# A change to a kernel

A Trainium2 kernel in raw Bass. Each change is traced through the code before it is run; then its result is given, and at the end why.

## The inputs

From the reference program:

~~~python
D_MODEL = 1024
BATCH = 1
SEQ = 1024
DEPTH = 1
DEC_BATCH = 8
DEC_SEQ = 4
PAST_LEN = 2048
PAGE_SIZE = 128
H_A = 8
DH_A = 64
W_A = H_A * DH_A
Q_BLOCK = 128
H_B = 8
DH_B = 64
W_B = H_B * DH_B
DECAY_LORA = 64
AAA_LORA = 64
GATE_LORA = 128
GN_EPS = 64e-5
N_GROUPS = 4
EXPERTS_PER_GROUP = 8
N_EXPERTS = N_GROUPS * EXPERTS_PER_GROUP
TOP_K_IN_GROUP = 2
D_EXPERT = 256
ROUTE_BLOCK = 256
NORM_EPS = 1e-6
FOX_COLS = 3 * W_A + H_A
RW_COLS = 3 * W_B + DECAY_LORA + AAA_LORA + GATE_LORA
GATE_COLS = 2 * D_MODEL
IN_COLS = FOX_COLS + RW_COLS + GATE_COLS
FOX_SPLITS = (W_A, 2 * W_A, 3 * W_A)
RW_SPLITS = (W_B, 2 * W_B, 3 * W_B, 3 * W_B + DECAY_LORA, 3 * W_B + DECAY_LORA + AAA_LORA)
kernel_name = "fox_rwkv7_hier_moe_step"
~~~

The reference program's inputs, by name, type and shape:

~~~text
x_prompt: float32 [1, 1024, 1024]
x_sample: float32 [8, 4, 1024]
cache_k: float32 [1, 160, 128, 8, 64]
cache_v: float32 [1, 160, 128, 8, 64]
cache_logf: float32 [1, 160, 128, 8]
page_table: int32 [8, 16]
state_wkv: float32 [1, 8, 8, 64, 64]
state_shift: float32 [1, 8, 1792]
norm_mix: float32 [1, 1024]
w_in: float32 [1, 1024, 5384]
b_f: float32 [1, 8]
mu_rw: float32 [1, 1792]
w0: float32 [1, 512]
w2: float32 [1, 64, 512]
a0: float32 [1, 512]
a2: float32 [1, 64, 512]
g2: float32 [1, 128, 512]
k_k: float32 [1, 512]
k_a: float32 [1, 512]
r_k: float32 [1, 8, 64]
lnx_w: float32 [1, 512]
lnx_b: float32 [1, 512]
p_a: float32 [1, 512, 1024]
p_b: float32 [1, 512, 1024]
w_o: float32 [1, 1024, 1024]
norm_ffn: float32 [1, 1024]
w_grp: float32 [1, 1024, 4]
w_exp: float32 [1, 1024, 32]
we_gate: float32 [1, 32, 1024, 256]
we_up: float32 [1, 32, 1024, 256]
we_down: float32 [1, 32, 256, 1024]
norm_final: float32 [1024]
~~~

## The kernel

This version passes the check below. Parts that the changes do not touch are left out, as marked.

~~~python
from contextlib import ExitStack, contextmanager
from itertools import accumulate
import numpy as np
import concourse.bass as bass
from concourse import mybir
P = 128
D = 1024
KD = D // P
SEQ, NB, TS = 1024, 8, 4
NS = NB * TS
NT = SEQ + NS
TT = SEQ // P
NTT = TT + 1
H, DH, W = 8, 64, 512
HP = H // 2
PAST, PAGE = 2048, 128
# ... lines 17 to 28 left out
SUB = 32
# ... lines 30 to 32 left out
FRONT_GATES = 4
# ... lines 34 to 102 left out
        self.sem, self.n = sem, 0
# ... lines 104 to 111 left out
def build(nc, a, upto=99):
    with ExitStack() as ctx:
        e = Shared()
        e.nc, e.a, e.ctx = nc, a, ctx
        e.sems, spare = {}, []
        def sem(name):
            if name not in e.sems:
                e.sems[name] = spare.pop() if spare else nc.alloc_semaphore(name=name)
            return e.sems[name]
        e.sem = sem
        e.sb = lambda name, shape, dt=F32: ctx.enter_context(nc.sbuf_tensor(name, shape, dt))
# ... lines 123 to 130 left out
        e.ones = e.sb("ones", [P, SEQ])
# ... lines 132 to 145 left out
        e.lf_d = dram("lf_rows", (H, NB * PAST))
# ... lines 147 to 151 left out
        e.xnT = rows[:, 0:KD * NT].rearrange("p (k n) -> p k n", k=KD)
# ... lines 153 to 155 left out
        for n, stage in enumerate(STAGES):
            if n <= upto:
                stage(e)
            if n + 1 < len(STAGES):
                done = list(e.sems.values())
                e.sems.clear()
                spare.extend(nc.alloc_semaphore(name=f"stage{n + 1}_{x}") for x in range(SEMAPHORES[n + 1]))
# ... lines 163 to 166 left out
        sb = lambda name, shape, dt=F32: ctx.enter_context(e.nc.sbuf_tensor(name, shape, dt))
# ... lines 168 to 181 left out
SLOT = 8
BG = 4
CHUNKS = NPG // 2
SLOTS = [x for _g in range(NB // BG) for x in ([("keys", _g, _n) for _n in range(CHUNKS)] + [("first", _g, 0)]
# ... lines 186 to 192 stand in the diff
    vec_loaded, const_loaded, table_loaded = sem("vec_loaded"), sem("const_loaded"), sem("table_loaded")
    x_loaded = [sem(f"x_loaded{k}") for k in range(KD)]
    w_loaded = [sem(f"qk_w_loaded{b}") for b in range(4)]
    wf_loaded, wv_loaded, spilled = sem("wf_loaded"), sem("wv_loaded"), sem("xn_spilled")
    ones_set, masks_set = sem("ones_set"), sem("masks_set")
# ... lines 198 to 206 stand in the diff
    ck_loaded = [sem(f"ck_loaded{b}") for b in range(2)]
    scored, biased, exped = sem("fox_scored"), sem("fox_biased"), sem("fox_exped")
    turned_lo, turned_hi, kept_lo, kept_hi = (sem("fox_turned_lo"), sem("fox_turned_hi"), sem("fox_kept_lo"),
                                              sem("fox_kept_hi"))
    mixed, out_done = sem("fox_mixed"), sem("fox_out")
    index_set, qs_zero, qs_ready = sem("index_set"), sem("qs_zero"), sem("qs_ready")
    column_loaded, lf_loaded, lf_scaled, lf_stored = (sem("column_loaded"), sem("lf_loaded"), sem("lf_scaled"),
                                                      sem("lf_stored"))
# ... lines 215 to 219 left out
    with memory(e) as (sb, ps), nc.Block() as block:
        qk, v_tok = sb("qk", [P, 2 * HP, NT]), sb("v_tok", [P, NTT, W])
        work = sb("fox_work", [P, 11456])
        wf = sb("wf", [P, KD, NS])
        table, index = sb("table", [P, NB * NPG], I32), sb("page_index", [P, NB * NPG], I32)
        column, rms = sb("page_column", [P, 1], I32), sb("rms", [P, 2, NTT])
        gates = sb("gates", [P, PAST])
        qs = sb("qs", [P, NB, HP, NS])
# ... lines 228 to 233 stand in the diff
        spare = v_tok[:].rearrange("p t n -> p (t n)")
# ... lines 235 to 240 stand in the diff
        wv = work[:, 0:KD * W].rearrange("p (k n) -> p k n", k=KD)
        k_tok = work[:, 4096:5120].rearrange("p (b n) -> p b n", b=2)
        fs = prob_d[:, 0:NT]
        z, ex, logfT = (work[0:H, 8192 + x * NT:8192 + (x + 1) * NT] for x in range(3))
        logf_tok = work[:, 11360:11432].rearrange("p (t h) -> p t h", t=NTT)
        prob = work[:, 0:4096].rearrange("p (u s n) -> p u s n", u=2, s=2)
        probT = work[:, 4096:6144].rearrange("p (s k n) -> p s k n", s=2, k=TT)
        ckb = work[:, 6144:10240].rearrange("p (b s n) -> p b s n", b=2, s=2)
        o_sb, ck_new = work[:, 10848:11360], work[:, 10560:10560 + TS]
        stat = work[:, 10820:10836].rearrange("p (u s x) -> p u s x", u=2, s=2)
        over_xn = e.xnT.rearrange("p k n -> p (k n)")[:, 0:PAGES_OVER_XN * W].rearrange("p (i n) -> p i n", n=W)
        sets = fa[:, 0:3], fb[:, 0:3]
        score = [fa[:, 2 * s:2 * s + 2].rearrange("p b n -> p (b n)") for s in range(2)]
        pt_lo, pt_hi, op, side = fb[:, 0], fb[:, 1], fb[:, 2, 0:P], fb[:, 2, 2 * P:4 * P]
        dec = fb[:, 3]
        size = lambda t: min(P, NT - t * P)
        half = lambda s: slice(64 * s, 64 * s + 64)
        his = lambda u: sum(UNITS_A[x][1] >= 4 for x in range(u))
        early = [(e.oaT.rearrange("p h n -> p (h n)")[:, NT:NT + 6 * W].rearrange("p (i n) -> p i n", n=W), 6),
                 (probT_d[:].rearrange("p k n -> p (k n)")[:, 0:4 * W].rearrange("p (i n) -> p i n", n=W), 4),
                 (prob_d[:, PAST + NS - 2 * W:].rearrange("p (i n) -> p i n", n=W), 2)]
# ... lines 262 to 288 left out
        def load_gates(eng, g):
            for b in range(BG):
                at = (g * BG + b) * PAST
                eng.dma_start(gates[32 * b:32 * b + 32, :], e.lf_d[:, at:at + PAST].unsqueeze(1).to_broadcast([H, TS, PAST])
                              ).then_inc(gates_loaded, 16)
        def slots_of(u):
            double = (TT + 1, 2 * TT + 1)
# ... lines 296 to 300 left out
        def _(sp):
            sp.dma_start(w[:, 0], a["w_in"][0]).then_inc(w_loaded[0], 16)
            for k in range(1, KD, 2):
                sp.dma_start(xg[:, k], a["xT"][k]).then_inc(x_loaded[k], 16)
            for j in range(1, 4):
# ... lines 306 to 312 stand in the diff
                    sp.dma_start(wv, a["w_v"]).then_inc(wv_loaded, 16)
                    sp.dma_start(e.xn_d, e.xnT).then_inc(spilled, 16)
            def load_page(i):
                n = sp.value_load(table[0:1, entry(i):entry(i) + 1], min_val=0, max_val=a["cache_v"].shape[0] - 1)
                if i >= FIRST_RING:
                    sp.wait_ge(pages_used, freed_by(i))
                src = (a["cache_kT"][ds(n, 1)].squeeze(0) if is_key(i)
                       else a["cache_v"][ds(n, 1)].rearrange("n p h d -> p (n h d)"))
                sp.dma_start(place(i), src).then_inc(even_loaded[i // SLOT % SLOT], 16)
            sp.wait_ge(lf_scaled, 1)
            sp.dma_start(e.lf_d.rearrange("h (p t) -> p h t", t=PAGE), lf).then_inc(lf_stored, 16)
            sp.wait_ge(table_loaded, 16)
            for i in range(0, PAGES_KEPT, 2):
# ... lines 326 to 332 stand in the diff
                n, at = size(t), slice(t * P, t * P + size(t))
                sp.wait_ge(k_kept, t + 1)
                sp.dma_start(a["k_out"][at, :], k_tok[0:n, t % 2]).then_inc(k_stored[t % 2], 16)
# ... lines 336 to 342 left out
                sp.wait_ge(v_kept, t + 1)
                sp.dma_start(a["v_out"][at, :], v_tok[0:n, t]).then_inc(stored, 16)
# ... lines 345 to 347 left out
            sp.wait_ge(logf_kept, 1)
            sp.dma_start(a["logf_out"][0:SEQ, :].rearrange("(t p) h -> p t h", p=P), logf_tok[:, 0:TT, :]).then_inc(stored, 16)
            sp.dma_start(a["logf_out"][SEQ:NT, :], logf_tok[0:NS, TT, :]).then_inc(stored, 16)
# ... lines 351 to 362 left out
            for b, used in ((0, 30), (1, 30), (2, 31), (3, 31)):
                sp.wait_ge(pages_used, used)
                sp.dma_start(e.xnT[:, 2 * b:2 * b + 2], e.xn_d[:, 2 * b:2 * b + 2]).then_inc(e.xn_back[b], 16)
        @block.gpsimd
        def _(pool):
# ... lines 368 to 382 left out
            pool.indirect_dma_start(out=lf.rearrange("p h t -> p (h t)"), out_offset=None,
# ... lines 384 to 388 left out
            pool.tensor_scalar(index[:], table[:], float(PAGE), e.c("token")[:, 0:1], ALU.mult, ALU.add).then_inc(index_set, 1)
            pool.memset(qs[:], 0.0).then_inc(qs_zero, 1)
            pool.wait_ge(lf_loaded, 16)
            pool.tensor_scalar(lf, lf, 8.0, None, ALU.mult).then_inc(lf_scaled, 1)
# ... lines 393 to 399 stand in the diff
            pool.wait_ge(v_made, NTT)
            pool.wait_ge(spilled, 16)
            for i in range(PAGES_KEPT + EARLY_PAGES + 1, FIRST_RING, 2):
# ... lines 403 to 410 left out
        def _(pe):
            ident = e.c("ident")
            def project(j, src, ks):
                for k in ks:
                    if j == 0:
                        if k and k % 2 == 0:
# ... lines 417 to 424 stand in the diff
                return mm
            pe.wait_ge(w_loaded[0], 16)
            project(0, xg, range(KD)).then_inc(made, 1)
            pe.wait_ge(sq_added, KD)
            pe.wait_ge(ones_set, 1)
            for t in range(NTT):
                mm = pe.matmul(fa[0:size(t), 1, 500 + t:501 + t], acc[:, t * P:t * P + size(t)], e.ones[:, 0:1],
                               start=True, stop=True)
            mm.then_inc(sums_made, 1)
            pe.wait_ge(w_loaded[1], 16)
            project(1, xg, range(4))
            pe.wait_ge(spread_set, 1)
            pe.wait_ge(const_loaded, 16)
            for t in range(NTT):
                n = size(t)
                out = (fa[:, 3], fb[:, 3])[t // 4][:, t % 4 * P:t % 4 * P + n] if t < TT else fa[:, 0, 480:480 + n]
# ... lines 441 to 475 stand in the diff
                for p in range(HP):
# ... lines 477 to 493 stand in the diff
                q, at = 32 * (b % BG), SEQ + b * TS
                mm = pe.matmul(fa[q:q + 32, 1, b // BG * TS:(b // BG + 1) * TS], e.c("spread")[0:H, :], logfT[:, at:at + TS],
# ... lines 496 to 504 stand in the diff
                    pe.wait_ge(logf_kept, 1)
                    pe.wait_ge(v_kept, NTT)
                    pe.wait_ge(masks_set, 1)
# ... lines 508 to 510 left out
                for c in range(0, n, 512):
                    m = min(512, n - c)
                    for s in range(2):
                        pe.matmul(score[s][:, c:c + m], qk[half(s), p, t * P:(t + 1) * P], qk[half(s), HP + p, c:c + m],
# ... lines 515 to 517 left out
            def turn_probs(u, s):
# ... lines 519 to 524 left out
                for k in range(min(t + 1, 4)):
                    mm = pe.transpose(pt_lo[:, k * P:(k + 1) * P], prob[:, u % 2, s, k * P:(k + 1) * P], ident)
# ... lines 527 to 578 left out
            def keys(g, n):
                x = page_slot(g, "keys", n)
                if n == 0:
                    if g:
                        pe.wait_ge(d_out, g)
                    else:
                        pe.wait_ge(k_kept, NTT)
                        pe.wait_ge(qs_ready, 2 * HP)
# ... lines 587 to 645 left out
        def _(act):
# ... lines 647 to 658 left out
                    act.activation(xg[:, k], xg[:, k], ACT.Copy, scale=e.v("norm_mix")[:, k:k + 1]).then_inc(xg_act, 1)
            act.wait_ge(sums_made, 1)
            act.activation(std[:, 0:TT], fa[:, 1, 500:500 + TT], ACT.Sqrt, scale=1.0 / D, bias=e.eps[:, 0:1])
            act.activation(std[0:NS, TT:NTT], fa[0:NS, 1, 500 + TT:501 + TT], ACT.Sqrt, scale=1.0 / D,
# ... lines 663 to 683 stand in the diff
                n, at = (t + 1) * P, (2 * p + s) * TT + t
                act.wait_ge(biased, 2 * u + s + 1)
                act.activation(prob[:, u % 2, s, 0:n], prob[:, u % 2, s, 0:n], ACT.Exp, scale=-1.0,
                               bias=stat[:, u % 2, s, 0:1], accum_out=e.sums[:, at:at + 1]).then_inc(exped, 1)
            def keep_low(u, s):
# ... lines 689 to 692 left out
                act.copy(probT[:, s, 0:n], pt_lo[:, 0:n * P].rearrange("p (k n) -> p k n", n=P)).then_inc(kept_lo, 1)
# ... lines 694 to 697 left out
            for u in range(NU):
# ... lines 699 to 705 left out
                act.copy(e.oaT[:, p, t * P:(t + 1) * P], op).then_inc(out_done, 1)
                if u % TT == 1 and 1 <= u // TT < HP - 1:
                    p = u // TT + 1
                    act.wait_ge(biased, 2 * TT * (p - 1))
# ... lines 710 to 717 left out
        def _(dve):
            dve.memset(e.ones[:], 1.0).then_inc(ones_set, 1)
# ... lines 720 to 735 left out
            dve.tensor_copy(e.identb[:], e.c("ident"))
            dve.tensor_copy(e.causalb[:], e.c("causal")).then_inc(masks_set, 1)
            dve.wait_ge(std_ready, 1)
            st.done(dve.reciprocal(rstd[:, 0:TT], std[:, 0:TT]))
            st.done(dve.reciprocal(rstd[0:NS, TT:NTT], std[0:NS, TT:NTT]))
            st.settle(dve)
            dve.tensor_copy(spread[:, 0:TT], rstd[:, 0:TT].unsqueeze(2).to_broadcast([P, TT, P]))
            dve.tensor_copy(spread[0:NS, TT], rstd[0:NS, TT:NTT].to_broadcast([NS, P])).then_inc(spread_set, 1)
            dve.wait_ge(rs_turned, 1)
            dve.tensor_copy(rb[:, 512:1024], fb[:, 3])
            dve.tensor_copy(rb[:, SEQ:NT], fa[:, 0, 480:480 + NS]).then_inc(rb_dve, 1)
            dve.wait_ge(rb_act, 1)
            dve.wait_ge(rb_dve, 1)
            thirds = lambda x: x.rearrange("p (c n) -> p c n", c=3)
            def keep_raw(j):
                dve.wait_ge(made, j + 1)
                dve.tensor_tensor(thirds(qk[:, j]), sets[j][:, :, 0:N3], thirds(rb), ALU.mult).then_inc(qk_dve, 1)
            keep_raw(0)
            for k in range(KD):
# ... lines 755 to 771 stand in the diff
                    dve.wait_ge(k_stored[t % 2], 16 * (t // 2))
                dve.tensor_copy(k_tok[0:size(t), t % 2], fb[0:size(t), t % 3]).then_inc(k_kept, 1)
            def sum_gates(g, c):
# ... lines 775 to 777 left out
                else:
                    dve.wait_ge(gates_summed, g * CHUNKS + c)
                dve.tensor_tensor_scan(gates[:, at], e.ones[:, 0:2 * P], gates[:, at], gates[:, at.start - 1:at.start] if c else 0.0,
# ... lines 781 to 794 stand in the diff
            keep_keys(2)
            dve.wait_ge(logf_turned, 1)
            dve.tensor_copy(logf_tok[:, 0:TT, :], fa[:, 0, 0:TT * H].rearrange("p (t h) -> p t h", t=TT))
            dve.tensor_copy(logf_tok[0:NS, TT, :], fa[0:NS, 0, TT * H:NTT * H])
            dve.tensor_scalar(lf_new[:], fa[:, 1, 0:2 * TS].rearrange("p (g t) -> p g t", g=2), 8.0, None,
                              ALU.mult).then_inc(logf_kept, 1)
            for t in range(3, NTT):
                keep_keys(t)
            def bias(u, s):
                p, t = UNITS_A[u]
                n = (t + 1) * P
                if u % TT == 0 and s == 0:
# ... lines 807 to 822 left out
            def keep_sample(g, c):
                dve.wait_ge(side_made, prob_side(g, c) + 1)
                if c < CHUNKS:
                    dve.tensor_copy(probT_d[:, 2 * c:2 * c + 2], side.rearrange("p (j n) -> p j n", j=2)).then_inc(side_kept, 1)
                else:
                    dve.tensor_copy(probT_d[0:NS, NPG], side[0:NS, 0:P]).then_inc(side_kept, 1)
# ... lines 829 to 892 left out
def stage_rwkv_front(e):
    nc, a, sem = e.nc, e.a, e.sem
# ... lines 895 to 904 left out
    made, kept, combined, pooled = sem("rw_made"), sem("rw_kept"), sem("rw_combined"), sem("rw_pooled")
    s_made, t_made, t4_again = sem("rw_s_made"), sem("rw_t_made"), sem("rw_t4_again")
# ... lines 907 to 919 left out
    PAIRS = [(HP + p, p) for p in range(HP)] + [(8, 9), (10, 11)] + [(14 + 2 * g, 15 + 2 * g) for g in range(FRONT_GATES // 2)]
    N_KEPT = len(PAIRS) - FRONT_GATES // 2
    HN, QN = NT // 2, NT // 4
    PLAIN = 4
    P1, P2, P6, P7, P5, P3, P4 = range(7)
    made_of = lambda q, i: PLAIN + 7 * q + i + 1
# ... lines 926 to 928 left out
    with memory(e) as (sb, ps), nc.Block() as block:
# ... lines 930 to 947 left out
        a11, a12, a21, a22 = (w[:, x, 4 * y:4 * y + 4] for x in range(2) for y in range(2))
        s1, s2 = (e.ones[:, x * W:(x + 1) * W].rearrange("p (k n) -> p k n", k=4) for x in range(2))
        s4 = e.sample[:].rearrange("p x n -> p (x n)")[:, 0:W].rearrange("p (k n) -> p k n", k=4)
        s3 = a21
        x11, x12, x21, x22 = (e.xnT[:, 4 * x:4 * x + 4, y * HN:(y + 1) * HN] for x in range(2) for y in range(2))
        t1x, t2x, t3x = x12, four(e.oaT[:, 0:2]), four(e.oaT[:, 2:4])
# ... lines 954 to 956 left out
        def result(q, x, h):
            row = e.u[:, PAIRS[q][x]] if q < N_KEPT else (t1s[0], t0)[x][:]
            return halves(row[:, h * HN:(h + 1) * HN])
        def bank_of(q, i):
            return pp[(PLAIN + 7 * q + i) % 2][:, :, 0:QN]
        @block.sync
        def _(sp):
            quads = [(a11, 0, 0), (a12, 0, 1), (a21, 1, 0), (a22, 1, 1)]
            def load_quad(q, x):
                to, j, y = quads[x]
                sp.dma_start(to, a["w_in"][8 + PAIRS[q][j]][:, 4 * y:4 * y + 4]).then_inc(quad_loaded[x], 16)
# ... lines 968 to 996 left out
            def store_gates(q):
                g = q - N_KEPT
                sp.wait_ge(pooled, 3 * q + 3)
                sp.dma_start(e.gate_d[2 * g + 1, :, HN:NT], t0[:, HN:NT]).then_inc(gate_stored[1], 16)
                sp.wait_ge(combined, 4 * q + 3)
                sp.dma_start(e.gate_d[2 * g], t1s[0][:]).then_inc(gate_stored[0], 16)
                if q + 1 < len(PAIRS):
                    sp.wait_ge(made, made_of(q, P4))
                    load_quad(q + 1, 3)
                sp.wait_ge(combined, 4 * q + 4)
                sp.dma_start(e.gate_d[2 * g + 1, :, 0:HN], t0[:, 0:HN]).then_inc(gate_stored[1], 16)
            for q in range(1, len(PAIRS)):
                sp.wait_ge(made, made_of(q - 1, P1))
                sp.wait_ge(s_made, 4 * q - 1)
                load_quad(q, 0)
                sp.wait_ge(made, made_of(q - 1, P2))
                sp.wait_ge(s_made, 4 * q)
# ... lines 1014 to 1016 left out
                sp.wait_ge(made, made_of(q - 1, P7))
                load_quad(q, 2)
                if q <= N_KEPT:
                    sp.wait_ge(made, made_of(q - 1, P4))
# ... lines 1021 to 1026 left out
            sp.wait_ge(made, made_of(len(PAIRS) - 1, P5))
            sp.dma_start(x12, e.xn_d[:, 0:4, HN:NT]).then_inc(x_back, 16)
# ... lines 1029 to 1038 left out
        def _(pool):
            pool.wait_ge(loaded_sums, 16 * H)
            for p in range(HP):
                pool.tensor_tensor(e.oaT[:, p, 0:SEQ], e.oaT[:, p, 0:SEQ], e.obT[:, p, 0:SEQ], ALU.mult).then_inc(divided, 1)
            def weight_sums(q):
                if q:
                    pool.wait_ge(made, made_of(q - 1, P4))
                else:
                    pool.wait_ge(made, 2)
                for x in range(2, 4):
                    pool.wait_ge(quad_loaded[x], 16 * (q + 1))
                pool.tensor_tensor(s1, a21, a22, ALU.add).then_inc(s_made, 1)
                pool.wait_ge(quad_loaded[0], 16 * (q + 1))
                pool.wait_ge(s_made, 4 * q + 1)
                pool.tensor_tensor(s2, s1, a11, ALU.subtract).then_inc(s_made, 1)
                pool.tensor_tensor(s3, a11, a21, ALU.subtract).then_inc(s_made, 1)
                pool.wait_ge(quad_loaded[1], 16 * (q + 1))
                pool.wait_ge(s_made, 4 * q + 3)
                pool.tensor_tensor(s4, a12, s2, ALU.subtract).then_inc(s_made, 1)
            def token_sum_again(at):
                for y in range(2):
                    pool.tensor_tensor(at[y], x21[:, 2 * y:2 * y + 2], t2x[:, 2 * y:2 * y + 2], ALU.subtract).then_inc(t4_again, 1)
            for q in range(len(PAIRS)):
                weight_sums(q)
                u12, u21, u22 = result(q, 0, 1), result(q, 1, 0), result(q, 1, 1)
                pool.wait_ge(kept, PLAIN + 4 * q + 3)
                pool.tensor_tensor(u12, u12, u21, ALU.add).then_inc(pooled, 1)
                if q == 5:
                    pool.wait_ge(pair_done, 3)
                    pool.wait_ge(t_made, 4)
# ... lines 1069 to 1076 left out
                pool.tensor_tensor(u12, u12, u22, ALU.add).then_inc(pooled, 1)
                pool.tensor_tensor(u22, u22, u21, ALU.add).then_inc(pooled, 1)
            pool.wait_ge(made, made_of(len(PAIRS) - 1, P5))
            pool.memset(e.ones[:, 0:P], 1.0)
        @block.tensor
        def _(pe):
# ... lines 1083 to 1127 left out
            for u in range(PLAIN):
                n, half = divmod(u, 2)
# ... lines 1130 to 1142 left out
                mm.then_inc(made, 1)
            def half_product(q, i, weights, tokens):
                out = bank_of(q, i)
                for k in range(4):
                    rhs = tokens[k // 2][:, k % 2] if isinstance(tokens, list) else tokens[:, k]
                    for c in range(2):
                        mm = pe.matmul(out[:, c], weights[:, k, :], rhs[:, c * QN:(c + 1) * QN], start=(k == 0), stop=(k == 3))
                mm.then_inc(made, 1)
                beside(time_of(q, i))
            for q in range(len(PAIRS)):
# ... lines 1153 to 1164 left out
                pe.wait_ge(s_made, 4 * q + 2)
                pe.wait_ge(t_made, 2)
                pe.wait_ge(kept, PLAIN + 4 * q + 2)
                half_product(q, P6, s2, t2x)
                pe.wait_ge(s_made, 4 * q + 3)
                pe.wait_ge(combined, 4 * q + 1)
                half_product(q, P7, s3, t3x)
                pe.wait_ge(t_made, 3)
                pe.wait_ge(kept, PLAIN + 4 * q + 3)
                half_product(q, P5, s1, t1x)
                pe.wait_ge(s_made, 4 * q + 4)
# ... lines 1176 to 1179 left out
                if q < 5:
                    pe.wait_ge(t_made, 4)
# ... lines 1182 to 1250 left out
        def _(dve):
# ... lines 1252 to 1259 left out
            def combine(t):
                nonlocal joined
                while joined < 4 * len(PAIRS):
# ... lines 1263 to 1266 left out
                    u11, u12, u21 = result(q, 0, 0), result(q, 0, 1), result(q, 1, 0)
# ... lines 1268 to 1303 left out
            spare = e.alpha[:, HP - 1], e.beta[:, HP - 1]
# ... lines 1305 to 1392 left out
def stage_rwkv_scan(e):
    nc, a, sem = e.nc, e.a, e.sem
# ... lines 1395 to 1399 left out
    w_loaded = [sem(f"gate_w_loaded{b}") for b in range(2)]
# ... lines 1401 to 1406 left out
    with memory(e) as (sb, ps), nc.Block() as block:
        two = lambda name: sb(name, [P, 2, HP, C])
        rt, mt, tt = sb("rt", [P, 2, 2, 2, 2, C]), two("mt"), two("tt")
        tok = sb("tokens", [P, 2, 2, 3, 2, C])
# ... lines 1411 to 1416 left out
        blocks, spare = sb("t_blocks_sb", [P, SUB, SUB]), sb("t_spare", [P, SUB // 2, SUB])
# ... lines 1418 to 1460 left out
        def _(pool):
# ... lines 1462 to 1478 left out
            def load_ring(c):
# ... lines 1480 to 1486 left out
                for kind in range(2):
                    for x, b, _ in quarters:
                        at, col = slice(64 * x + SUB * b, 64 * x + SUB * b + SUB), slice(SUB * b, SUB * b + SUB)
# ... lines 1490 to 1502 left out
        def _(pe):
            ident = e.c("ident")
# ... lines 1505 to 1534 left out
            def tokens(c):
# ... lines 1536 to 1678 left out
        def _(dve):
# ... lines 1680 to 1682 left out
            def solve(g):
# ... lines 1684 to 1695 left out
                for y in range(2):
                    if y:
                        dve.wait_ge(turned_stored, 128 * g + 64)
                    half = blocks[:, :, y * SUB // 2:(y + 1) * SUB // 2].rearrange("p i j -> p j i")
# ... lines 1700 to 1761 left out
def stage_mix(e):
    nc, a, sem = e.nc, e.a, e.sem
# ... lines 1764 to 1771 left out
    e.select = e.mix_mem.enter_context(nc.sbuf_tensor("select", [P, NS], F32))
# ... lines 1773 to 1782 left out
    picks_set, parts_made, parts_kept, parts_summed = (sem("mix_picks_set"), sem("mix_parts_made"), sem("mix_parts_kept"),
                                                        sem("mix_parts_summed"))
    g_loaded = [sem(f"mix_gate_loaded{b}") for b in range(2)]
    made, gated, summed, used = sem("mix_made"), sem("mix_gated"), sem("mix_summed"), sem("mix_used")
# ... lines 1787 to 1792 left out
    uv_masked, o_made, o_kept, s_made, s_added = (sem("rs_uv_masked"), sem("rs_o_made"), sem("rs_o_kept"), sem("rs_s_made"),
# ... lines 1794 to 1796 left out
    NBK, HN = 3, SEQ // 2
    with memory(e) as (sb, ps), nc.Block() as block:
# ... lines 1799 to 1809 left out
        spare = e.xnT.rearrange("p k n -> p (k n)")
# ... lines 1811 to 1877 left out
        def _(pe):
# ... lines 1879 to 1903 left out
            ident = e.c("ident")
# ... lines 1905 to 1957 left out
            def fold(h):
# ... lines 1959 to 1965 left out
                for k in range(KD):
                    half = feature_half(k % 2)
# ... lines 1968 to 2125 left out
            st.then(dve, dve.tensor_tensor(e.select[:], e.c("ident")[:, 0:NS], e.c("ident")[:, NS:2 * NS], ALU.add))
            st.then(dve, dve.tensor_tensor(e.select[:], e.select[:], e.c("ident")[:, 2 * NS:3 * NS], ALU.add))
            dve.tensor_tensor(e.select[:], e.select[:], e.c("ident")[:, 3 * NS:4 * NS], ALU.add).then_inc(picks_set, 1)
            dve.tensor_tensor(e.pick[:], e.c("ident")[:, 0:GE], e.c("ident")[:, 64:64 + GE], ALU.add).then_inc(picks_set, 1)
# ... lines 2130 to 2180 left out
    (at, P) for at in range(FIN_ROWS * (GR - 1), NT, P))
# ... lines 2182 to 2184 left out
def stage_experts(e):
    nc, a, sem = e.nc, e.a, e.sem
# ... lines 2187 to 2190 left out
    N3 = NT // 3
    NPAIR, NPROD, NADD, LOADED = TT // 2, 7, 12, 1
    RANK_AFTER = (1, 1)
    size = lambda t: P if t else NS
    half = KD // 2
# ... lines 2196 to 2202 left out
    r_exp_in, r_exped, m_ready, ranked = sem("r_exp_in"), sem("r_exped"), sem("r_m_ready"), sem("r_ranked")
# ... lines 2204 to 2236 left out
        spare = e.obT[:].rearrange("p h n -> p (h n)")
# ... lines 2238 to 2601 left out
            def result(t):
                pe.wait_ge(aT_ready, t + 1)
                after(pe, y_ready, t)
                for u in sorted({u for _, _, u in PIECES[t % 3]}):
                    after(pe, wd_loaded[u], 16 * (t // 3 + (u >= LOADED)))
                down(pe, t % 2, PIECES[t % 3], made_y)
# ... lines 2608 to 2927 left out
SEMAPHORES = (100, 45, 45, 49, 95)
# ... lines 2929 to 2940 left out
    wf = np.zeros((KD, P, NS), np.float32)
# ... lines 2942 to 2946 left out
        at = VEC_AT[name][0]
# ... lines 2948 to 2996 left out
    fp, fs = split(o["logf_out"], H)
# ... lines 2998 to 3004 left out
~~~

## The check

Each version is built for the chip and then run in the instruction-level simulator with its race detector on. The run must end, and the outputs must be finite and agree with the reference within bounds. A version can fail by a data race, a semaphore race, a deadlock, NaN or inf, wrong values, a read of memory that it has not written, or a refusal by the build. The simulator fills memory that was never written with NaN and refuses most reads of bytes that still belong to an earlier tile.

## Change 1, to the kernel above

~~~diff
--- before.py
+++ after.py
@@ -186,7 +186,11 @@
                                               + [("values", _g, _n) for _n in range(CHUNKS)])]
 def stage_fox(e):
     nc, a, sem = e.nc, e.a, e.sem
-    N3 = NT // 3
+    N3, HN, QN = NT // 3, NT // 2, NT // 4
+    PAIRS, RAW = ((2, 3), (4, 5), (6, 7)), 2
+    P1, P2, P6, P7, P5, P3, P4 = range(7)
+    made_of = lambda q, i: RAW + 7 * q + i + 1
+    ALL_MADE = RAW + 7 * len(PAIRS)
     st = e.steps["dve"]
     UNITS_A = [(p, t) for p in range(HP) for t in TILE_ORDER]
     NU = len(UNITS_A)
@@ -198,9 +202,11 @@
     squared, sq_added, xg_act, xg_dve = sem("x_squared"), sem("x_sq_added"), sem("xg_act"), sem("xg_dve")
     sums_made, std_ready, spread_set, rs_turned = sem("x_sums"), sem("x_std"), sem("rs_spread"), sem("rs_turned")
     rb_act, rb_dve, xn_ready = sem("rb_act"), sem("rb_dve"), sem("xn_ready")
-    made, qk_act, qk_dve = sem("qk_made"), sem("qk_act"), sem("qk_dve")
-    f_made, f_kept, z_made, z_ready, m_ready = sem("f_made"), sem("f_kept"), sem("z_made"), sem("z_ready"), sem("f_m")
-    exp_ready, ln_ready, logf_ready = sem("f_exp"), sem("f_ln"), sem("logf_ready")
+    made, qk_act, qk_dve, qk_pool = sem("qk_made"), sem("qk_act"), sem("qk_dve"), sem("qk_pool")
+    s_made, t_made, t1_made, select_set = sem("qk_s_made"), sem("qk_t_made"), sem("qk_t1_made"), sem("v_select_set")
+    parts_made, parts_kept = sem("v_parts_made"), sem("v_parts_kept")
+    forgets_step = sem("forgets_step")
+    F_MADE, F_KEPT, Z_MADE, Z_READY, M_READY, EXP_READY, LN_READY, LOGF_READY = range(1, 9)
     c_ready, c_stored, logf_turned, logf_kept = sem("c_ready"), sem("c_stored"), sem("logf_turned"), sem("logf_kept")
     v_made, v_kept, k_turned, k_kept = sem("v_made"), sem("v_kept"), sem("k_turned"), sem("k_kept")
     k_stored, stored = [sem(f"k_stored{b}") for b in range(2)], sem("fox_stored")
@@ -228,6 +234,7 @@
         prob_d, probT_d = sb("dec_prob", [P, PAST + NS]), sb("dec_probT", [P, NPG + 1, P])
         stat_d, lf_new = sb("dec_stat", [P, 16]), sb("lf_new", [P, 2, TS])
         kept_pages = sb("pages", [P, PAGES_KEPT, W])
+        select = sb("v_select", [P, NS])
         fa, fb = ps("fox_a", [P, 4, 512]), ps("fox_b", [P, 4, 512])
         w = e.oaT.rearrange("p h n -> p (h n)")[:, 0:4 * KD * P].rearrange("p (b k n) -> p b k n", b=4, k=KD)
         xg = work[:, 0:KD * NT].rearrange("p (k n) -> p k n", k=KD)
@@ -235,6 +242,21 @@
         sq = spare[:, 0:2 * NT].rearrange("p (b n) -> p b n", b=2)
         acc, rb = spare[:, 2 * NT:3 * NT], spare[:, 3 * NT:4 * NT]
         first_raw = rb
+        quads_of = lambda v: v.rearrange("p (k n) -> p k n", k=4)
+        x11, x12, x21, x22 = (e.xnT[:, 4 * x:4 * x + 4, y * HN:(y + 1) * HN] for x in range(2) for y in range(2))
+        t3x, t2x = (quads_of(spare[:, x * 4 * HN:(x + 1) * 4 * HN]) for x in range(2))
+        t1x = quads_of(work[:, KD * NT:KD * NT + 4 * HN])
+        t4x = quads_of(probT_d[:].rearrange("p k n -> p (k n)")[:, 0:4 * HN])
+        s1, s2, s4 = (quads_of(work[:, 4096 + x * W:4096 + (x + 1) * W]) for x in range(3))
+        def quads(q):
+            at = PAIRS[q][0] % 4
+            return [w[:, at + x, 4 * y:4 * y + 4] for x in range(2) for y in range(2)]
+        def result(q, x, h):
+            return qk[:, PAIRS[q][x], h * HN:(h + 1) * HN].rearrange("p (c n) -> p c n", c=2)
+        def bank_of(q, i):
+            n = 7 * q + i
+            return (fb, fa)[n % 2 if n else 1][:, 0:2, 0:QN]
+        v_parts = work[:, 10848:11360]
         spread = prob_d[:, 0:NTT * P].rearrange("p (t n) -> p t n", t=NTT)
         std, rstd = rms[:, 0], rms[:, 1]
         lf = probT_d[:, 0:H]
@@ -306,7 +328,11 @@
                 sp.dma_start(w[:, j], a["w_in"][j]).then_inc(w_loaded[j], 16)
             sp.dma_start(wf[:], a["w_f"]).then_inc(wf_loaded, 16)
             for j in range(4, 2 * HP):
-                sp.wait_ge(made, j - 3)
+                if j < 6:
+                    sp.wait_ge(made, j - 3)
+                else:
+                    sp.wait_ge(s_made, 4)
+                    sp.wait_ge(made, made_of(0, P4))
                 sp.dma_start(w[:, j % 4], a["w_in"][j]).then_inc(w_loaded[j % 4], 16)
                 if j == 5:
                     sp.wait_ge(xn_ready, KD)
@@ -326,7 +352,7 @@
                 load_page(i)
             sp.wait_ge(lf_stored, 16)
             load_gates(sp, 0)
-            sp.wait_ge(made, 2 * HP)
+            sp.wait_ge(made, ALL_MADE)
             for i in range(PAGES_KEPT, PAGES_KEPT + EARLY_PAGES, 2):
                 load_page(i)
             for t in range(NTT):
@@ -393,7 +419,36 @@
             pool.wait_ge(index_set, 1)
             for i in range(1, PAGES_KEPT, 2):
                 load_page(i)
-            pool.wait_ge(made, 2 * HP)
+            pool.tensor_tensor(select[:], e.c("ident")[:, 0:NS], e.c("ident")[:, NS:2 * NS], ALU.add).then_inc(select_set, 1)
+            for x in range(2, 4):
+                pool.wait_ge(select_set, x - 1)
+                pool.tensor_tensor(select[:], select[:], e.c("ident")[:, x * NS:(x + 1) * NS], ALU.add).then_inc(select_set, 1)
+            for q in range(len(PAIRS)):
+                a11, a12, a21, a22 = quads(q)
+                u12, u21, u22 = result(q, 0, 1), result(q, 1, 0), result(q, 1, 1)
+                for j in PAIRS[q]:
+                    pool.wait_ge(w_loaded[j % 4], 16 * (j // 4 + 1))
+                if q:
+                    pool.wait_ge(made, made_of(q - 1, P4))
+                else:
+                    pool.wait_ge(xn_ready, 6)
+                pool.tensor_tensor(s1, a21, a22, ALU.add).then_inc(s_made, 1)
+                pool.wait_ge(s_made, 4 * q + 1)
+                pool.tensor_tensor(s2, s1, a11, ALU.subtract).then_inc(s_made, 1)
+                pool.tensor_tensor(a21, a11, a21, ALU.subtract).then_inc(s_made, 1)
+                if q == 0:
+                    pool.wait_ge(xn_ready, KD)
+                    pool.tensor_tensor(t1x, x12, x11, ALU.subtract).then_inc(t1_made, 1)
+                pool.wait_ge(s_made, 4 * q + 3)
+                pool.tensor_tensor(s4, a12, s2, ALU.subtract).then_inc(s_made, 1)
+                pool.wait_ge(qk_act, 4 * q + 3)
+                pool.tensor_tensor(u12, u12, u21, ALU.add).then_inc(qk_pool, 1)
+                pool.wait_ge(qk_act, 4 * q + 4)
+                pool.wait_ge(qk_dve, RAW + 4 * q + 2)
+                pool.wait_ge(qk_pool, 3 * q + 1)
+                pool.tensor_tensor(u12, u12, u22, ALU.add).then_inc(qk_pool, 1)
+                pool.tensor_tensor(u22, u22, u21, ALU.add).then_inc(qk_pool, 1)
+            pool.wait_ge(made, ALL_MADE)
             pool.wait_ge(lf_stored, 16)
             for i in range(PAGES_KEPT + 1, PAGES_KEPT + EARLY_PAGES, 2):
                 load_page(i)
@@ -417,8 +472,6 @@
                             pe.wait_ge(xg_act, k // 2)
                         else:
                             pe.wait_ge(xg_dve, (k + 3) // 2 if k else 1)
-                    if j == 2:
-                        pe.wait_ge(xn_ready, k + 1)
                     for c in range(3):
                         mm = pe.matmul(sets[j % 2][:, c, 0:N3], w[:, j % 4, k, :], src[:, k, c * N3:(c + 1) * N3],
                                        start=(k == 0), stop=(k == KD - 1))
@@ -441,35 +494,84 @@
                 mm = pe.transpose(out, spread[0:n, t], ident[0:n, 0:n])
             mm.then_inc(rs_turned, 1)
             project(1, xg, range(4, KD)).then_inc(made, 1)
-            for j in range(2, 2 * HP):
-                pe.wait_ge(w_loaded[j % 4], 16 * (j // 4 + 1))
-                pe.wait_ge(qk_dve, j - 1)
-                if j >= 4:
-                    pe.wait_ge(qk_act, j - 3)
-                project(j, e.xnT, range(KD)).then_inc(made, 1)
-            pe.wait_ge(wf_loaded, 16)
-            pe.wait_ge(qk_dve, 2 * HP - 1)
-            pe.wait_ge(qk_act, 2 * HP - 3)
-            for k0 in (0, 4):
-                for c in range(3):
-                    for q in range(4):
-                        mm = pe.matmul(fa[32 * q:32 * q + 32, c, 0:N3], wf[:, k0 + q, :], e.xnT[:, k0 + q, c * N3:(c + 1) * N3],
-                                       start=(k0 == 0), stop=(k0 == 4))
-            mm.then_inc(f_made, 1)
+            def half_product(q, i, weights, tokens):
+                out = bank_of(q, i)
+                for k in range(4):
+                    for c in range(2):
+                        mm = pe.matmul(out[:, c], weights[:, k, :], tokens[:, k, c * QN:(c + 1) * QN], start=(k == 0), stop=(k == 3))
+                mm.then_inc(made, 1)
+            def forgets():
+                pe.wait_ge(wf_loaded, 16)
+                pe.wait_ge(xn_ready, KD)
+                pe.wait_ge(qk_dve, RAW)
+                for k0 in (0, 4):
+                    for c in range(3):
+                        for q in range(4):
+                            mm = pe.matmul(fb[32 * q:32 * q + 32, c, 0:N3], wf[:, k0 + q, :],
+                                           e.xnT[:, k0 + q, c * N3:(c + 1) * N3], start=(k0 == 0), stop=(k0 == 4))
+                mm.then_inc(forgets_step, 1)
+            for q in range(len(PAIRS)):
+                a11, a12, a21, a22 = quads(q)
+                for j in PAIRS[q]:
+                    pe.wait_ge(w_loaded[j % 4], 16 * (j // 4 + 1))
+                if q:
+                    pe.wait_ge(qk_dve, RAW + 4 * q - 1)
+                else:
+                    pe.wait_ge(qk_dve, 1)
+                    pe.wait_ge(xn_ready, 4)
+                half_product(q, P1, a11, x11)
+                if q:
+                    pe.wait_ge(qk_dve, RAW + 4 * q)
+                else:
+                    forgets()
+                    pe.wait_ge(qk_act, 2)
+                half_product(q, P2, a12, x21)
+                pe.wait_ge(s_made, 4 * q + 2)
+                pe.wait_ge(t_made, 2)
+                if q:
+                    pe.wait_ge(qk_act, 4 * q + 2)
+                else:
+                    pe.wait_ge(forgets_step, F_KEPT)
+                half_product(q, P6, s2, t2x)
+                pe.wait_ge(s_made, 4 * q + 3)
+                pe.wait_ge(qk_dve, RAW + 4 * q + 1)
+                half_product(q, P7, a21, t3x)
+                pe.wait_ge(t1_made, 1)
+                pe.wait_ge(qk_act, 4 * q + 3)
+                half_product(q, P5, s1, t1x)
+                pe.wait_ge(s_made, 4 * q + 4)
+                pe.wait_ge(qk_dve, RAW + 4 * q + 2)
+                half_product(q, P3, s4, x22)
+                pe.wait_ge(t_made, 3)
+                pe.wait_ge(qk_act, 4 * q + 4)
+                half_product(q, P4, a22, t4x)
             def values_of(t):
                 if t == 0:
                     pe.wait_ge(wv_loaded, 16)
                 if t >= 2:
                     pe.wait_ge(v_kept, t - 1)
                 n = size(t)
+                if t == TT:
+                    pe.wait_ge(v_kept, t)
+                    pe.wait_ge(select_set, 3)
+                    pe.wait_ge(parts_kept, 1)
+                    pe.matmul(fb[0:n, 3], select[:], v_parts, start=True, stop=True).then_inc(v_made, 1)
+                    return
                 for k in range(KD):
                     mm = pe.matmul((fa[0:n, 3], fb[0:n, 3])[t % 2], e.xnT[:, k, t * P:t * P + n], wv[:, k, :],
                                    start=(k == 0), stop=(k == KD - 1))
                 mm.then_inc(v_made, 1)
+            def sampled_values():
+                pe.wait_ge(v_kept, TT - 1)
+                for k0 in (0, 4):
+                    for q in range(4):
+                        mm = pe.matmul(fa[32 * q:32 * q + 32, 3], e.xnT[:, k0 + q, SEQ:NT], wv[:, k0 + q, :],
+                                       start=(k0 == 0), stop=(k0 == 4))
+                mm.then_inc(parts_made, 1)
             def turn_keys(t):
                 if t == 0:
-                    pe.wait_ge(qk_dve, 2 * HP)
-                    pe.wait_ge(qk_act, 2 * HP - 2)
+                    pe.wait_ge(qk_dve, RAW + 4 * len(PAIRS))
+                    pe.wait_ge(qk_pool, 3 * len(PAIRS))
                 if t >= 3:
                     pe.wait_ge(k_kept, t - 2)
                 n = size(t)
@@ -477,17 +579,17 @@
                     mm = pe.transpose(fb[0:n, t % 3, p * P:(p + 1) * P], qk[:, HP + p, t * P:t * P + n], ident)
                 mm.then_inc(k_turned, 1)
             values_of(0)
-            pe.wait_ge(f_kept, 1)
+            pe.wait_ge(qk_dve, RAW + 4 * len(PAIRS) - 1)
             for c in range(3):
                 mm = pe.matmul(fa[0:H, c, 0:N3], e.c("gather8"), fs[:, c * N3:(c + 1) * N3], start=True, stop=True)
-            mm.then_inc(z_made, 1)
+            mm.then_inc(forgets_step, 1)
             values_of(1)
             turn_keys(0)
             values_of(2)
             turn_keys(1)
             turn_keys(2)
             values_of(3)
-            pe.wait_ge(logf_ready, 1)
+            pe.wait_ge(forgets_step, LOGF_READY)
             for t in range(NTT):
                 pe.transpose(fa[0:size(t), 0, t * H:(t + 1) * H], logfT[:, t * P:t * P + size(t)], ident[0:H, 0:H])
             for b in range(NB):
@@ -496,9 +598,14 @@
                                start=True, stop=True)
             mm.then_inc(logf_turned, 1)
             for t in range(4, NTT):
-                values_of(t)
-                turn_keys(t - 1)
-            turn_keys(NTT - 1)
+                if t == TT:
+                    sampled_values()
+                    turn_keys(t - 1)
+                    turn_keys(t)
+                    values_of(t)
+                else:
+                    values_of(t)
+                    turn_keys(t - 1)
             def scores(u):
                 p, t = UNITS_A[u]
                 if u == 0:
@@ -663,21 +770,31 @@
                            bias=e.eps[0:NS, 0:1]).then_inc(std_ready, 1)
             act.wait_ge(rs_turned, 1)
             act.copy(rb[:, 0:512], fa[:, 3]).then_inc(rb_act, 1)
-            for j in range(2, 2 * HP):
-                act.wait_ge(made, j + 1)
-                act.copy(qk[:, j, 0:2 * N3].rearrange("p (c n) -> p c n", c=2), sets[j % 2][:, 0:2, 0:N3]).then_inc(qk_act, 1)
-            act.wait_ge(f_made, 1)
-            act.wait_ge(spread_set, 1)
-            act.copy(fs.rearrange("p (c n) -> p c n", c=3), fa[:, 0:3, 0:N3]).then_inc(f_kept, 1)
+            for q in range(len(PAIRS)):
+                act.wait_ge(made, made_of(q, P1))
+                act.copy(result(q, 0, 0), bank_of(q, P1)).then_inc(qk_act, 1)
+                act.copy(result(q, 0, 1), bank_of(q, P1)).then_inc(qk_act, 1)
+                if q == 0:
+                    act.wait_ge(forgets_step, F_MADE)
+                    act.wait_ge(spread_set, 1)
+                    act.copy(fs.rearrange("p (c n) -> p c n", c=3), fb[:, 0:3, 0:N3]).then_inc(forgets_step, 1)
+                act.wait_ge(made, made_of(q, P6))
+                act.copy(result(q, 1, 0), bank_of(q, P6)).then_inc(qk_act, 1)
+                act.wait_ge(made, made_of(q, P5))
+                act.copy(result(q, 1, 1), bank_of(q, P5)).then_inc(qk_act, 1)
             def keep_values(t):
                 act.wait_ge(v_made, t + 1)
-                act.copy(v_tok[0:size(t), t], (fa[0:size(t), 3], fb[0:size(t), 3])[t % 2]).then_inc(v_kept, 1)
+                act.copy(v_tok[0:size(t), t], (fa[0:size(t), 3], fb[0:size(t), 3])[t % 2 if t < TT else 1]).then_inc(v_kept, 1)
             keep_values(0)
-            act.wait_ge(m_ready, 1)
-            act.activation(ex, ex, ACT.Exp).then_inc(exp_ready, 1)
-            act.wait_ge(exp_ready, 1)
-            act.activation(ex, ex, ACT.Ln, bias=e.ones[0:H, 0:1]).then_inc(ln_ready, 1)
+            act.wait_ge(forgets_step, M_READY)
+            act.activation(ex, ex, ACT.Exp).then_inc(forgets_step, 1)
+            act.wait_ge(forgets_step, EXP_READY)
+            act.activation(ex, ex, ACT.Ln, bias=e.ones[0:H, 0:1]).then_inc(forgets_step, 1)
             for t in range(1, NTT):
+                if t == TT:
+                    act.wait_ge(parts_made, 1)
+                    act.wait_ge(logf_kept, 1)
+                    act.copy(v_parts, fa[:, 3]).then_inc(parts_kept, 1)
                 keep_values(t)
             def weigh(u, s):
                 p, t = UNITS_A[u]
@@ -755,17 +872,39 @@
                 dve.tensor_tensor(e.xnT[:, k], xg[:, k], rb, ALU.mult).then_inc(xn_ready, 1)
                 if k == 3:
                     keep_raw(1)
-            for j in range(2, 2 * HP):
-                dve.wait_ge(made, j + 1)
-                dve.tensor_copy(qk[:, j, 2 * N3:NT], sets[j % 2][:, 2, 0:N3]).then_inc(qk_dve, 1)
-                if j == HP:
-                    dve.wait_ge(qs_zero, 1)
-                    dve.wait_ge(qk_dve, HP)
-                    for s in range(2):
-                        for p in range(HP):
-                            col = (2 * p + s) * TS
-                            dve.tensor_copy(qs[half(s), :, p, col:col + TS],
-                                            qk[half(s), p, SEQ:NT].rearrange("p (b t) -> p b t", t=TS)).then_inc(qs_ready, 1)
+            dve.wait_ge(xn_ready, KD)
+            dve.wait_ge(qk_dve, RAW)
+            dve.tensor_tensor(t3x, x22, x12, ALU.subtract).then_inc(t_made, 1)
+            dve.wait_ge(t_made, 1)
+            dve.tensor_tensor(t2x, t3x, x11, ALU.add).then_inc(t_made, 1)
+            dve.wait_ge(t_made, 2)
+            dve.wait_ge(lf_stored, 16)
+            dve.tensor_tensor(t4x, x21, t2x, ALU.subtract).then_inc(t_made, 1)
+            def sampled_queries():
+                dve.wait_ge(qs_zero, 1)
+                for s in range(2):
+                    for p in range(HP):
+                        col = (2 * p + s) * TS
+                        dve.tensor_copy(qs[half(s), :, p, col:col + TS],
+                                        qk[half(s), p, SEQ:NT].rearrange("p (b t) -> p b t", t=TS)).then_inc(qs_ready, 1)
+            for q in range(len(PAIRS)):
+                u11, u12, u21 = result(q, 0, 0), result(q, 0, 1), result(q, 1, 0)
+                dve.wait_ge(qk_act, 4 * q + 1)
+                dve.wait_ge(made, made_of(q, P2))
+                dve.tensor_tensor(u11, bank_of(q, P2), u11, ALU.add).then_inc(qk_dve, 1)
+                if q == 1:
+                    dve.wait_ge(qk_pool, 3)
+                    dve.wait_ge(qk_dve, RAW + 4)
+                    sampled_queries()
+                dve.wait_ge(qk_pool, 3 * q + 1)
+                dve.wait_ge(made, made_of(q, P7))
+                dve.tensor_tensor(u21, bank_of(q, P7), u12, ALU.add).then_inc(qk_dve, 1)
+                dve.wait_ge(qk_pool, 3 * q + 2)
+                dve.wait_ge(made, made_of(q, P3))
+                dve.tensor_tensor(u12, bank_of(q, P3), u12, ALU.add).then_inc(qk_dve, 1)
+                dve.wait_ge(qk_pool, 3 * q + 3)
+                dve.wait_ge(made, made_of(q, P4))
+                dve.tensor_tensor(u21, bank_of(q, P4), u21, ALU.add).then_inc(qk_dve, 1)
             def keep_keys(t):
                 dve.wait_ge(k_turned, t + 1)
                 if t >= 2:
@@ -781,14 +920,14 @@
                                        ALU.mult, ALU.subtract).then_inc(gates_summed, 1)
             for c in range(CHUNKS):
                 sum_gates(0, c)
-            dve.wait_ge(z_made, 1)
-            dve.tensor_scalar(thirds(z), fa[0:H, 0:3, 0:N3], e.v("b_f")[0:H, :], None, ALU.add).then_inc(z_ready, 1)
-            dve.wait_ge(z_ready, 1)
-            dve.scalar_tensor_tensor(ex, z, -1.0, z, ALU.mult, ALU.min).then_inc(m_ready, 1)
+            dve.wait_ge(forgets_step, Z_MADE)
+            dve.tensor_scalar(thirds(z), fa[0:H, 0:3, 0:N3], e.v("b_f")[0:H, :], None, ALU.add).then_inc(forgets_step, 1)
+            dve.wait_ge(forgets_step, Z_READY)
+            dve.scalar_tensor_tensor(ex, z, -1.0, z, ALU.mult, ALU.min).then_inc(forgets_step, 1)
             keep_keys(0)
-            dve.wait_ge(ln_ready, 1)
-            dve.scalar_tensor_tensor(logfT, z, 0.0, ex, ALU.min, ALU.subtract).then_inc(logf_ready, 1)
-            dve.wait_ge(logf_ready, 1)
+            dve.wait_ge(forgets_step, LN_READY)
+            dve.scalar_tensor_tensor(logfT, z, 0.0, ex, ALU.min, ALU.subtract).then_inc(forgets_step, 1)
+            dve.wait_ge(forgets_step, LOGF_READY)
             st.then(dve, dve.tensor_tensor_scan(ex[:, 0:SEQ], e.ones[0:H, 0:SEQ], logfT[:, 0:SEQ], 0.0, ALU.mult, ALU.add))
             dve.tensor_scalar(z[:, 0:SEQ], ex[:, 0:SEQ], -8.0, None, ALU.mult).then_inc(c_ready, 1)
             keep_keys(1)
~~~

### Trace

1. The diff, in order.
   - Constants: HN = 528, QN = 264, PAIRS (2,3), (4,5), (6,7), RAW = 2, `made_of(q, i)` = 3 + 7q + i, ALL_MADE = 23.
   - Semaphores: eight forget-gate names go. `qk_pool`, `s_made`, `t_made`, `t1_made`, `select_set`, `parts_made`, `parts_kept` and `forgets_step` come.
   - SBUF: a new `select` tensor, 128 bytes per partition.
   - Views: t3x and t2x over `spare`, t1x in `work`, t4x in `probT_d`, s1/s2/s4 in `work`, `v_parts` in `work`. `bank_of` uses fa/fb banks 0 and 1.
   - SP: loads of j = 6 and 7 wait on `s_made` and `made_of(0, P4)`. A later wait becomes ALL_MADE.
   - Pool: builds `select`, the weight sums, t1x and part of the combining.
   - PE: seven half products per pair replace `project`, `forgets` moves to fb, and the sample values go through partial sums.
   - ACT: copies products and parts. The gate chain is counted on one semaphore.
   - DVE: token sums, the sampled queries and the combining.

2. Semaphore count: eight removed (`f_made, f_kept, z_made, z_ready, m_ready, exp_ready, ln_ready, logf_ready`) and eight added. The total asked of the 100 of stage 0 does not change.

3. Does `forgets_step` let a wait be met by the wrong increment? PE gives 1. ACT waits for 1 and gives 2. PE waits F_KEPT = 2 before P6 of pair 0 and only later gives 3. DVE waits for 3 and gives 4, waits for 4 and gives 5. ACT waits for 5 and gives 6, waits for 6 and gives 7. DVE waits for 7 and gives 8. Each increment follows a wait for the one before it, so the chain is ordered.

4. Weight slots. Pair 0 uses slots 2, 3; pair 1 uses slots 0, 1 (j = 4, 5); pair 2 uses slots 2, 3 again (j = 6, 7). Waits on `w_loaded[j % 4]` are 16, 32, 32. Reloading slots 2 and 3 must follow Pool's four sums and PE's last product of pair 0. `sp.wait_ge(s_made, 4)` and `sp.wait_ge(made, made_of(0, P4))`, value 9, cover both.

5. s1, s2 and s4 occupy work 4096 to 5632, which lies on xg k = 3, 4 and 5. Is xg finished there? Pool waits `xn_ready` 6. On DVE, `keep_raw(1)` stands after k = 3 and waits `made` 2, so `xn_ready` 5 and 6 come after PE's raw products. DVE's own reads of k up to 5 are done too. This closes.

6. Token sums. t3x is spare 0 to 2112 and t2x is spare 2112 to 4224, over acc and rb. DVE waits `xn_ready` KD and `qk_dve` RAW first, so rb has had its printed reads. acc was read before `sums_made`, which rb itself depends on. t1x is work 8448 to 10560, past xg's end at 8448. z, ex, logfT and, later, ckb overlap it, but Z_MADE comes from PE after the last P5, and PE matmuls complete in program order.

7. PSUM. Pair 0: P1 fa, P2 fa, P6 fb, P7 fa, P5 fb, P3 fa, P4 fb.
   - P1 waits `qk_dve` 1, which frees fa of raw 0.
   - `forgets` in fb waits `qk_dve` 2. P2 waits `qk_act` 2, after both copies of P1.
   - P6 waits F_KEPT, P7 waits `qk_dve` 3, P5 waits `qk_act` 3, P3 waits `qk_dve` 4, P4 waits `qk_act` 4.
   - Pair 1 starts with P1 in fa (n = 7) at `qk_dve` 5 and P2 in fb at 6. Pair 2 starts with n = 14 in fb at `qk_dve` 9.
   Each bank pair is reused only after its reader has finished. A half product has runs of 264 floats, inside one 2 KiB bank.

8. Arithmetic of one pair. u11 = P1 + P2. Pool makes u12 = P1 + P6, then DVE makes u21 = P7 + u12. Pool makes u12 + P5 and u22 = P5 + u21, DVE adds P3 to u12 and P4 to u21. With s3 = a11 − a21, t3 = x22 − x12, s2 = a21 + a22 − a11 and t2 = t3 + x11, this is the Winograd form; t4 = x21 − t2 agrees in sign with adding P4. No wrong value is seen.

9. t4x lies on probT_d 0 to 2112 and `lf = probT_d[:, 0:H]` (H × P values per partition at most) is in it, so it must follow the store of lf. DVE has `dve.wait_ge(lf_stored, 16)` right before the t4x subtraction. Who increments `lf_stored`, and when? The printed producer is on SP: `sp.dma_start(e.lf_d.rearrange(...), lf).then_inc(lf_stored, 16)`, after `sp.wait_ge(lf_scaled, 1)`. On the SP queue this stands after the whole loop `for j in range(4, 2 * HP)`.
   - SP, j = 4 waits `made` 1. j = 5 waits `made` 2, then `xn_ready` KD, and issues wv and the spill. Both can be met.
   - SP, j = 6 waits `s_made` 4, then `made` 9. Only after it and j = 7 does SP reach the lf store.

10. Can `made` reach 9 without `lf_stored`? After the two raw increments, P1 gives 3 and P2 gives 4. P6 needs `t_made` 2, which DVE gives before its lf wait, so `made` 5 is reached. P7 has `pe.wait_ge(qk_dve, RAW + 4 * q + 1)` = 3. That increment is the u11 addition in DVE's pair loop, which stands behind `dve.wait_ge(lf_stored, 16)`. DVE is stopped there, so P7 never starts and `made` stays at 5. P4 would also need `pe.wait_ge(t_made, 3)`, the t4x increment, behind the same wait.

11. The cycle: SP waits for `made` 9, PE for `qk_dve` 3, DVE for `lf_stored` 16, and the store that would give it is later on SP. Could Pool or ACT break it? Pool sets `lf_scaled` early, which does not help SP at j = 6. ACT only copies products that PE made. Pool's printed later code waits on `lf_stored` rather than giving it. Some lines of SP and Pool are left out, but the store of lf is printed with its own increment, and a second one of 16 before it would void the waits that `load_gates` rests on.

12. Remaining places. `v_parts` lies on logfT's last columns, and ACT waits `logf_kept`, after PE's logfT transposes. The `select` matmul waits `select_set` 3 and `parts_kept` 1. The sampled queries wait `qk_pool` 3 and `qk_dve` 6, after pairs (2,3); u22 of pair 0 is Pool's third increment. None fails earlier.

13. Weighing: no race or illegal operand was found on the way to the stop. The cycle of steps 9 to 11 is met on every schedule, in pair 0, since it comes from the queue order of SP and DVE. The forecast is a deadlock in the first stage.

Verdict before the run: it deadlocks (chance of passing: 3 in 100).

### Result

The version deadlocked.

~~~text
DeadlockException: Deadlock detected!
simulate(): machine quiescent with 50 timeline(s) still parked — deadlock:
  core 0 I-2100: parked on SemWait { wait: SyncWait { sync_type: semaphore, id: 142, ant_name: Some("qk_act"), wait_mode: sem_ge_imm, wait_value: Some(4), wait_reg: None }, receive_overhead_ns: 8 }
  core 0 I-2760: parked on SemWait { wait: SyncWait { sync_type: semaphore, id: 143, ant_name: Some("qk_dve"), wait_mode: sem_ge_imm, wait_value: Some(3), wait_reg: None }, receive_overhead_ns: 29 }
  core 0 I-4795: parked on SemWait { wait: SyncWait { sync_type: semaphore, id: 141, ant_name: Some("qk_made"), wait_mode: sem_ge_imm, wait_value: Some(7), wait_reg: None }, receive_overhead_ns: 8 }
[cut]
~~~

## Trying a fix

Steps 9 to 11 found this cycle. In the message, `qk_dve` 3 is PE's P7 wait, `qk_made` 7 ACT's P5 wait and `qk_act` 4 Pool's. SP's and DVE's entries are not shown; the message is cut. The lf store must precede SP's j = 6 waits.

~~~diff
--- before.py
+++ after.py
@@ -339,4 +339,6 @@
                     sp.dma_start(wv, a["w_v"]).then_inc(wv_loaded, 16)
                     sp.dma_start(e.xn_d, e.xnT).then_inc(spilled, 16)
+                    sp.wait_ge(lf_scaled, 1)
+                    sp.dma_start(e.lf_d.rearrange("h (p t) -> p h t", t=PAGE), lf).then_inc(lf_stored, 16)
             def load_page(i):
                 n = sp.value_load(table[0:1, entry(i):entry(i) + 1], min_val=0, max_val=a["cache_v"].shape[0] - 1)
@@ -346,6 +348,4 @@
                        else a["cache_v"][ds(n, 1)].rearrange("n p h d -> p (n h d)"))
                 sp.dma_start(place(i), src).then_inc(even_loaded[i // SLOT % SLOT], 16)
-            sp.wait_ge(lf_scaled, 1)
-            sp.dma_start(e.lf_d.rearrange("h (p t) -> p h t", t=PAGE), lf).then_inc(lf_stored, 16)
             sp.wait_ge(table_loaded, 16)
             for i in range(0, PAGES_KEPT, 2):
~~~

The store now needs only `lf_scaled`, which Pool gives before its pair loop, so DVE can make t4x and the pair additions, and `made` reaches 9. The DMA, its count of 16 and the order of t4x after it stay. Recounted PSUM, weight-slot and combining waits hold for all three pairs. The remaining risk is a race with a left-out line, or a later fault that the deadlock hid. Chance of passing: 85 in 100.

The patched version passed the check.

The pass confirms that the earlier store lets pair 0 finish; the patched version was not run on a chip. The patch cures the fault and keeps the whole change. The forecast's "needs only `lf_scaled`" is too narrow: on SP the store also stands behind `made` 2 and `sp.wait_ge(xn_ready, KD)`, both of which are reached without any DVE step behind `lf_stored`. "Must precede" is too strict: it holds for a store kept on SP's queue, but a store issued from another queue would not stand behind the j = 6 waits. In return, the j = 6 load now also waits for `lf_scaled`.

## Why change 1 failed

The rule is that a queue passes its waits in order, so a store stands behind every wait ahead of it on that queue. The rule is read from the code; the message agrees with it in the places of PE, ACT and Pool, while the entries of SP and DVE are cut. Before the change the store also followed the loop, but the loop's `made` waits needed no DVE step behind `lf_stored`. A chip would hang too: the Trainium skill's page on debugging hangs lists an unsatisfiable set of semaphore waits as a cause.

The trace in hindsight. Steps 9 to 11 decided it, and they hold. Step 11 excluded another source of `lf_stored` in the left-out lines by argument; the deadlock and the moved store support it. Pool's place in the message, at its wait for `qk_act` 4, also shows that it had already passed the scaling of lf. The safety arguments of steps 5 to 8 and 12 are at most partly tested by the failing run, which stopped in pair 0; the patched version keeps those lines and passed in the simulator. No second fault showed.

To carry over. When a scratch view is laid over a buffer that a DMA still has to store, and the new writer waits for that store, check where the store stands on its issuing queue. Every wait ahead of it there must be reachable without the work that the new wait holds back.
